# A change to a kernel

A Trainium2 kernel in raw Bass. Each change is traced through the code before it is run; then its result is given, and at the end why.

## The inputs

From the reference program:

~~~python
D_MODEL = 1024
BATCH = 1
SEQ = 256
DEPTH = 1
GRID_W = 64
CTX_LEN = 256
HG_HEADS = 4
HG_DK = 128
HG_DV = 128
GLA_HEADS = 4
GLA_DK = 64
GLA_DV = 128
GLA_GATE_RANK = 16
GLA_GATE_NORM = 16.0
HG_KW = HG_HEADS * HG_DK
HG_VW = HG_HEADS * HG_DV
GLA_KW = GLA_HEADS * GLA_DK
GLA_VW = GLA_HEADS * GLA_DV
D_MIX = HG_VW + GLA_VW
CHUNK = 64
PEER_HEADS = 8
PEER_NKEYS = 128
PEER_EXPERTS = PEER_NKEYS * PEER_NKEYS
PEER_DQ = 256
PEER_TOPK = 16
PEER_BLOCK = 128
ALPHA = (2.0 * DEPTH) ** 0.25
BETA = (8.0 * DEPTH) ** -0.25
EPS = 1e-6
LB_FLOOR = 1e-30
IN_SPLITS = (HG_KW, HG_KW, HG_KW, HG_VW, HG_VW, GLA_KW, GLA_KW, GLA_VW, GLA_VW, GLA_GATE_RANK, GLA_GATE_RANK)
D_IN = sum(IN_SPLITS)
IN_SPLIT_POINTS = [int(p) for p in np.cumsum(IN_SPLITS)[:-1]]
DEPTH_2 = 2
Q_BLOCK = 128
D_MIX_2 = D_MODEL
LRU_WIDTH = D_MIX_2 // 2
LRU_BLOCKS = 8
LRU_BLOCK_W = LRU_WIDTH // LRU_BLOCKS
CONV_W = 4
RG_C = 8.0
ATTN_WIDTH = D_MIX_2 - LRU_WIDTH
DIFF_HEADS = 4
DIFF_DH = DIFF_VDIM // 2
def setup_inputs(seed=0):
    out = dict(first_inputs(seed))
    for name, value in second_inputs(seed + 1).items():
        if name != "x":
            out[name + "_2"] = value
    return out
def setup_inputs(seed=0):
    import zlib
    import numpy as np
    out = dict(_drawn_inputs(seed))
    spreads = {}
    factors = {'ctx': 3.005,
     'c_ctx': 3.117,
     'b_ada': 3.127,
     'b_gk': 8.0,
     'hg_norm': 8.0,
     'gla_norm': 8.0,
     'ln1_g_2': 3.965,
     'ln2_g_2': 2.983,
     'gate_a_b_2': 8.0,
     'gate_x_b_2': 8.0,
     'lam_q1_2': 8.0,
     'lam_k1_2': 4.793,
     'lam_k2_2': 3.232,
     'subln_g_2': 8.0,
     'final_g_2': 2.889}
    for name, (base, spread) in spreads.items():
        noise = np.random.default_rng([zlib.crc32(name.encode()), seed]).standard_normal(out[name].shape)
        drawn = base * np.exp(spread * noise) if base else spread * noise
        out[name] = __import__('jax').numpy.asarray(drawn.astype(out[name].dtype))
    for name, factor in factors.items():
        out[name] = (out[name] * factor).astype(out[name].dtype)
    return out
~~~

## The kernel

This version passes the check below. Parts that the changes do not touch are left out, as marked.

~~~python
from contextlib import ExitStack
import numpy as np
import concourse.bass as bass
from concourse import mybir
F32 = mybir.dt.float32
I32 = mybir.dt.int32
U32 = mybir.dt.uint32
ALU = mybir.AluOpType
ACT = mybir.ActivationFunctionType
AX = mybir.AxisListType
P = 128
D = 1024
C = D // P
# ... lines 14 to 16 left out
U = 4
# ... lines 18 to 34 left out
DEPTH_2 = 2
# ... lines 36 to 50 left out
    at, out = 0, {}
# ... lines 52 to 55 left out
COLS, NVEC = column_map()
# ... lines 57 to 59 left out
        self.sem = sem
        self.base = 0
    def at(self, k):
        return self.base + k
    def passed(self, k):
        self.base += k
class Steps:
    def __init__(self, eng, count, start=0):
        self.eng, self.count, self.k, self.start = eng, count, 0, start
# ... lines 69 to 72 left out
class Core:
    def __init__(self, nc, ctx):
        self.nc, self.ctx = nc, ctx
        self.counts = {}
        self.bank = [ctx.enter_context(nc.psum_tensor(f"bank{i}", [P, 512], F32)) for i in range(8)]
        self.slot = [ctx.enter_context(nc.sbuf_tensor(f"slot{u}", [P, C, P], F32)) for u in range(U)]
        self.landed = [self.count(f"tile_landed_{u}") for u in range(U)]
# ... lines 80 to 82 left out
    def sb(self, ctx, name, shape, dt=F32):
        return ctx.enter_context(self.nc.sbuf_tensor(name, shape, dt))
    def count(self, name):
        if name not in self.counts:
            self.counts[name] = Count(self.ctx.enter_context(self.nc.semaphore(name)))
        return self.counts[name]
    def load_tile(self, sp, u, tile):
        sp.dma_start(self.slot[u][:].rearrange("p c m -> p (c m)"), tile).then_inc(self.landed[u].sem, 16)
def project(core, tiles, T, products, evacuate, next_tiles, engine="vector", done="tiles_out"):
    nc = core.nc
    used, free = core.tiles_used, core.bank_free
    rounds = T // U
    with nc.Block() as block:
        @block.sync
        def _(sp):
            if rounds > 1:
                with sp.Fori(1, rounds) as i:
                    for u in range(U):
                        sp.wait_ge(used.sem, used.at(1 - U) + i * U + u)
                        core.load_tile(sp, u, tiles(i * U + u))
            for u in range(U):
                sp.wait_ge(used.sem, used.at(T - U + u + 1))
                if next_tiles is not None:
                    core.load_tile(sp, u, next_tiles(u))
        @block.tensor
        def _(pe):
            with pe.Fori(0, rounds) as i:
                for u in range(U):
                    pe.wait_ge(core.landed[u].sem, core.landed[u].at(16) + i * 16)
                    pe.wait_ge(free.sem, free.at(u + 1) + i * U)
                    products(pe, i * U + u, u).then_inc(used.sem, 1)
# ... lines 114 to 133 left out
def norm(core, x, n, out, centre, groups, xc, sq):
# ... lines 135 to 137 left out
    scaled, shifted, own = core.count("scaled"), core.count("shifted"), core.count("norm_vector_steps")
    mean, var, std, rstd = core.bank[4], core.bank[5], core.std, core.rstd
    src = xc if centre else x
    n_scaled = C * len(groups)
    with nc.Block() as block:
        @block.tensor
        def _(pe):
            if centre:
                for c in range(C):
                    last = nc.tensor.matmul(mean[:, 0:n], core.avg[:], x[:, c, 0:n], start=(c == 0), stop=(c == C - 1))
                last.then_inc(mean_ready.sem, 1)
            for c in range(C):
                pe.wait_ge(squared.sem, squared.at(c + 1))
                last = nc.tensor.matmul(var[:, 0:n], core.avg[:], sq[:, c, 0:n], start=(c == 0), stop=(c == C - 1))
            last.then_inc(var_ready.sem, 1)
# ... lines 153 to 169 left out
        def _(act):
            for c in range(C):
                if centre:
                    act.wait_ge(centred.sem, centred.at(c + 1))
                nc.scalar.activation(sq[:, c, 0:n], src[:, c, 0:n], ACT.Square).then_inc(squared.sem, 1)
            act.wait_ge(var_ready.sem, var_ready.at(1))
            nc.scalar.activation(std[:, 0:n], var[:, 0:n], ACT.Sqrt, bias=core.col("eps", 0)).then_inc(std_ready.sem, 1)
            k = 0
            for lo, hi, gain, shift in groups:
                for c in range(C):
                    k += 1
                    if shift is not None:
                        act.wait_ge(scaled.sem, scaled.at(k))
                        nc.scalar.activation(out[:, c, lo:hi], out[:, c, lo:hi], ACT.Identity, bias=shift[:, c:c + 1])\
                            .then_inc(shifted.sem, 1)
    mean_ready.passed(1 if centre else 0)
    centred.passed(C if centre else 0)
    squared.passed(C)
    var_ready.passed(1)
    std_ready.passed(1)
# ... lines 190 to 236 stand in the diff
    soft, ls_ready, diff, keyed = (core.count(x) for x in ("softplus_ready", "log_sigmoid_ready", "key_log_ready", "keys_ready"))
    bound, lse = core.count("bounds_ready"), core.count("excess_ready")
    zf = z[:].rearrange("p s t n -> p (s t n)")
    tf = zt[:].rearrange("p s t n -> p (s t n)")
    lf = la[:].rearrange("p s t n -> p (s t n)")
# ... lines 242 to 245 left out
    with nc.Block() as block:
# ... lines 247 to 276 left out
        def _(act):
# ... lines 278 to 285 left out
            nc.scalar.activation(tf, tf, ACT.Ln, bias=one).then_inc(soft.sem, 1)
# ... lines 287 to 296 left out
            nc.scalar.activation(tf, tf, ACT.Ln, bias=one).then_inc(lse.sem, 1)
# ... lines 298 to 301 left out
def kernel_program(nc, a):
    with ExitStack() as ctx:
        core = Core(nc, ctx)
        vec = core.sb(ctx, "vec", [P, NVEC])
        const = core.sb(ctx, "const", [P, N_CONST, P])
        core.avg = core.sb(ctx, "avg", [P, P])
        core.avg_head = core.sb(ctx, "avg_head", [P, P])
        core.std = core.sb(ctx, "std", [P, L])
        core.rstd = core.sb(ctx, "rstd", [P, L])
        core.zeros = core.sb(ctx, "zeros", [P, 512])
        core.vcols = lambda name: vec[:, COLS[name][0]:COLS[name][0] + COLS[name][1]]
        core.col = lambda name, j: vec[:, COLS[name][0] + j:COLS[name][0] + j + 1]
        core.ident = const[:, 0, :]
        core.rot = const[:, 1, :]
        core.iota = const[:, 2, :]
        core.sel = const[:, 3:3 + EXPERTS, :]
        core.before = const[:, 3 + EXPERTS, :]
        core.x1 = core.sb(ctx, "x1", [P, C, N])
# ... lines 320 to 326 stand in the diff
def start(core, a, vec, const):
    nc = core.nc
    loaded, filled = core.count("start_loaded"), core.count("start_filled")
    with nc.Block() as block:
        @block.sync
        def _(sp):
            sp.dma_start(vec[:], a["vec"]).then_inc(loaded.sem, 16)
            for u in range(U):
                core.load_tile(sp, u, a["w_ada"][u])
            sp.dma_start(const[:], a["const"].rearrange("b p n -> p b n")).then_inc(loaded.sem, 16)
            sp.wait_ge(loaded.sem, 32)
        @block.vector
        def _(dve):
            nc.vector.memset(core.avg[:], 1.0 / D).then_inc(filled.sem, 1)
            nc.vector.memset(core.avg_head[:], 1.0 / P).then_inc(filled.sem, 1)
            nc.vector.memset(core.zeros[:], 0.0).then_inc(filled.sem, 1)
            dve.wait_ge(filled.sem, 3)
            dve.sem_inc(core.bank_free.sem, U)
            dve.sem_inc(core.pair_free.sem, 2)
# ... lines 346 to 354 left out
        sb = lambda name, shape, dt=F32: core.sb(ctx, name, shape, dt)
# ... lines 356 to 392 left out
def add_residual(core, a, w, moving, x, out, tmp, gate, next_tiles, load_x=None, alpha=None):
    nc = core.nc
    own = core.count("residual_gated")
# ... lines 396 to 400 left out
            def _(sp):
                sp.dma_start(x[:], load_x).then_inc(loaded.sem, 16)
                sp.wait_ge(loaded.sem, loaded.at(16))
        loaded.passed(16)
    def evacuate(dve, t, u):
        nc.vector.tensor_scalar(tmp[:, u, :], core.bank[u][:, 0:N], gate(t), None, ALU.mult).then_inc(own.sem, 1)
        dve.wait_ge(own.sem, base + t + 1)
        return nc.vector.scalar_tensor_tensor(out[:, bass.ds(t, 1), :], x[:, bass.ds(t, 1), :],
                                              1.0 if alpha is None else alpha,
                                              tmp[:, u:u + 1, :], ALU.mult, ALU.add)
    project(core, lambda t: a[w][t], C, feature_products(core, moving, 0, N), evacuate, next_tiles)
    own.passed(C)
def mixer_inputs(core, a, x, s2, z, v_a, v_b, lat, k_f, k_b, q):
# ... lines 414 to 421 stand in the diff
        loaded = core.count("mixer_loaded")
        with nc.Block() as block:
            @block.sync
            def _(sp):
                sp.dma_start(x[:], a["x"]).then_inc(loaded.sem, 16)
# ... lines 427 to 453 stand in the diff
        h = x
        def to_z(dve, t, u):
            return nc.vector.tensor_copy(s2[:, bass.ds(t, 1), :], core.bank[u][:, :].rearrange("p (o n) -> p o n", o=1))
        zz = s2
        project(core, lambda t: a["w_in"][t], 8, feature_products(core, h, 0, L), to_z, lambda u: a["w_in"][8 + u])
        own = core.count("inputs_spread")
        with nc.Block() as block:
            @block.vector
            def _(dve):
                for d in range(2):
                    for s in range(2):
                        nc.vector.tensor_copy(z[:, s, 6 * d:6 * d + 4, :], zz[:, 4 * d:4 * d + 4, s * NC:s * NC + N])\
                            .then_inc(own.sem, 1)
# ... lines 467 to 472 left out
            def _(dve):
                for k in (k_f, k_b):
                    nc.vector.tensor_copy(k[:, 0, 4:6, :], s2[:, 0:2, 0:NC]).then_inc(own.sem, 1)
                    for j in range(2):
                        nc.vector.tensor_copy(as_grid(k[:, 1, 4 + j:5 + j, :]), swap_grid(s2[:, j:j + 1, NC:L])).then_inc(own.sem, 1)
                for j in range(2):
                    nc.vector.tensor_scalar(as_grid(q[:, 4 + j:5 + j, :]), swap_grid(s2[:, 2 + j:3 + j, NC:L]), 0.125, None, ALU.mult)\
                        .then_inc(own.sem, 1)
# ... lines 481 to 499 left out
        with nc.Block() as block:
# ... lines 501 to 513 left out
            def _(dve):
# ... lines 515 to 520 left out
                for d in range(2):
                    for j in range(2):
                        dve.wait_ge(gated.sem, gated.at(2 * d + j + 1))
                        for s in range(2):
                            nc.vector.tensor_scalar(z[:, s, 6 * d + 4 + j, :], core.bank[4 + 2 * d + j][:, s * NC:s * NC + N],
                                                    core.col("b_gk", 2 * d + j), None, ALU.add).then_inc(own.sem, 1)
# ... lines 527 to 530 left out
            def _(act):
                nc.scalar.activation(q[:, 0:4, :], lat[:, 0:4, :], ACT.Copy).then_inc(core.count("queries_copied").sem, 1)
# ... lines 533 to 538 left out
def running_sums(core, la, b):
    nc = core.nc
    with ExitStack() as ctx:
        keep = core.sb(ctx, "keep", [P, 6 * N])
        filled, summed = core.count("keep_filled"), core.count("sums_ready")
        with nc.Block() as block:
            @block.vector
            def _(dve):
# ... lines 547 to 550 left out
                for s in range(2):
                    src = la[:, s, 0:6, :].rearrange("p t n -> p (t n)")
                    dst = b[:, s, 0:6, :].rearrange("p t n -> p (t n)")
                    nc.vector.tensor_tensor_scan(dst, keep[:], src, 0.0, ALU.mult, ALU.add).then_inc(summed.sem, 1)
                    src = la[:, s, 6:12, :].rearrange("p t n -> p (t n)")
                    dst = b[:, s, 6:12, :].rearrange("p t n -> p (t n)")
                    nc.vector.tensor_tensor_scan(dst[:, ::-1], keep[:], src[:, ::-1], 0.0, ALU.mult, ALU.add).then_inc(summed.sem, 1)
# ... lines 558 to 561 left out
    sb = lambda name, shape, dt=F32: core.sb(ctx, name, shape, dt)
# ... lines 563 to 618 left out
        def _(act):
            for d in range(2):
                for s in range(2):
                    act.wait_ge(gaps.sem, gaps.at(4 * d + 2 * s + 2))
                    nc.scalar.activation(end[:, s, d, :, :], end[:, s, d, :, :], ACT.Exp)
                    nc.scalar.activation(kd[:, s, 6 * d:6 * d + 6, :], kd[:, s, 6 * d:6 * d + 6, :], ACT.Exp).then_inc(decays.sem, 1)
# ... lines 625 to 658 left out
    sb = lambda name, shape, dt=F32: core.sb(ctx, name, shape, dt)
# ... lines 660 to 676 left out
        def _(sp):
            sp.dma_start(mask[:], a["mask"].rearrange("l p n -> p l n")).then_inc(loaded.sem, 16)
            sp.wait_ge(loaded.sem, loaded.at(16))
# ... lines 680 to 722 left out
        def _(act):
            for l in range(LEVELS):
                h, w = 1 << l, l % 2
                act.wait_ge(gaps.sem, gaps.at(2 * l + 2))
                for f, side, sign in ((df, 1, 1.0), (df, 0, -1.0), (db, 0, 1.0), (db, 1, -1.0)):
                    v = halves(f[:, w], h)[:, :, side, :]
                    nc.scalar.activation(v, v, ACT.Exp, scale=sign).then_inc(factors.sem, 1)
# ... lines 730 to 748 left out
def mixer_outputs(core, q, b, st, v_a, v_b, scores, o, la):
# ... lines 750 to 752 left out
    with nc.Block() as block:
        @block.scalar
        def _(act):
            for d in range(2):
                nc.scalar.activation(qd[:, d], b[:, 1, 6 * d:6 * d + 6, :], ACT.Exp).then_inc(decay.sem, 1)
        @block.vector
        def _(dve):
# ... lines 760 to 762 left out
            for g in range(4):
                dve.wait_ge(made.sem, made.at(g + 1))
                src = core.bank[g][:, :].rearrange("p (h n) -> p h n", n=N)
# ... lines 766 to 791 left out
def head_norms(core, ctx, o, lat, mix):
# ... lines 793 to 795 left out
    squared, meant, rooted, own, gated = (core.count(x) for x in ("head_squared", "head_mean", "head_root", "head_vector_steps", "head_gates"))
    with nc.Block() as block:
        @block.scalar
        def _(act):
            nc.scalar.activation(sg[:], lat[:, 4:12, :], ACT.Silu).then_inc(gated.sem, 1)
            for g in range(4):
                nc.scalar.activation(sq[:, 2 * g:2 * g + 2, :], o[:, 2 * g:2 * g + 2, :], ACT.Square).then_inc(squared.sem, 1)
            for g in range(4):
                act.wait_ge(meant.sem, meant.at(g + 1))
                nc.scalar.activation(sq[:, 2 * g:2 * g + 2, :], core.bank[g][:, :].rearrange("p (h n) -> p h n", n=N), ACT.Sqrt,
                                     bias=core.col("eps", 0)).then_inc(rooted.sem, 1)
        @block.tensor
        def _(pe):
            for g in range(4):
                pe.wait_ge(squared.sem, squared.at(g + 1))
                nc.tensor.matmul(core.bank[g][:, :], core.avg_head[:], sq[:, 2 * g:2 * g + 2, :].rearrange("p h n -> p (h n)"),
                                 start=True, stop=True).then_inc(meant.sem, 1)
# ... lines 813 to 826 left out
def retrieval(core, a):
    nc = core.nc
    with ExitStack() as ctx:
        sb = lambda name, shape, dt=F32: core.sb(ctx, name, shape, dt)
# ... lines 831 to 851 left out
        own = core.count("retrieved")
        with nc.Block() as block:
            @block.vector
            def _(dve):
                for c in range(C):
                    nc.vector.tensor_scalar(y[:, c, :], y[:, c, :], core.mod[:, 40 + c, 0:1], None, ALU.mult).then_inc(own.sem, 1)
                dve.wait_ge(own.sem, own.at(C))
                nc.vector.scalar_tensor_tensor(pre[:], core.x1[:], ALPHA, y[:], ALU.mult, ALU.add).then_inc(own.sem, 1)
        own.passed(C + 1)
        norm(core, pre, N, core.x1, True, [(0, N, core.vcols("ln_gamma1"), core.vcols("ln_beta1"))], xc, y)
def choose(core, a, qt, tt, picked):
    nc = core.nc
    with ExitStack() as ctx:
        sb = lambda name, shape, dt=F32: core.sb(ctx, f"{name}_{tt}", shape, dt)
# ... lines 866 to 880 left out
        loaded, scored, own, expd, ready, turned, kept = (
            core.count(x) for x in ("keys_loaded", "keys_scored", "choose_vector_steps", "choice_exp", "choice_ready",
                                    "choice_turned", "choice_kept"))
        with nc.Block() as block:
            @block.sync
            def _(sp):
                sp.dma_start(keys[:], a["keys"]).then_inc(loaded.sem, 16)
                sp.wait_ge(loaded.sem, loaded.at(16))
# ... lines 889 to 902 left out
            def _(dve):
# ... lines 904 to 930 left out
                nc.vector.tensor_tensor(out[:, 2], top[:], top[:, :, 0:1].broadcast_to([P, HEADS, TOPK]), ALU.subtract).then_inc(ready.sem, 1)
# ... lines 932 to 950 left out
            def _(act):
                act.wait_ge(ready.sem, ready.at(1))
                nc.scalar.activation(out[:, 2], out[:, 2], ACT.Exp).then_inc(expd.sem, 1)
# ... lines 954 to 961 left out
def spread_weights(core, ctx, picked, weights):
    nc = core.nc
    B = 4
# ... lines 965 to 967 left out
    rounds = N // (2 * B)
    iota_b = core.iota.rearrange("p (o n) -> p o n", o=1).broadcast_to([P, B, P])
    with nc.Block() as block:
        @block.vector
        def _(dve):
            dve.sem_inc(made.sem, 2)
            with dve.Fori(0, rounds) as i:
                for w in range(2):
                    t0 = i * (2 * B) + w * B
                    dve.wait_ge(made.sem, made.at(w + 1) + i * 2)
                    for j in range(B):
                        nc.vector.tensor_scalar(one_a[:, w, j, :], core.iota, picked[:, 0, bass.ds(t0 + j, 1)], None, ALU.is_equal)\
                            .then_inc(marked.sem, 1)
                        nc.vector.tensor_scalar(one_b[:, w, j, :], core.iota, picked[:, 1, bass.ds(t0 + j, 1)],
                                                picked[:, 2, bass.ds(t0 + j, 1)], ALU.is_equal, ALU.mult).then_inc(marked.sem, 1)
        @block.scalar
        def _(act):
            with act.Fori(0, rounds) as i:
                for w in range(2):
                    act.wait_ge(made.sem, made.at(2 + w + 1) + i * 2)
                    nc.scalar.activation(weights[:, bass.ds(i * (2 * B) + w * B, B), :], core.bank[w][:, :].rearrange("p (b n) -> p b n", n=P),
                                         ACT.Copy).then_inc(kept.sem, 1)
        @block.tensor
        def _(pe):
            pe.sem_inc(kept.sem, 2)
            with pe.Fori(0, rounds) as i:
                for w in range(2):
                    pe.wait_ge(marked.sem, marked.at(2 * B * (w + 1)) + i * (4 * B))
                    pe.wait_ge(kept.sem, kept.at(w + 1) + i * 2)
                    for j in range(B):
                        last = nc.tensor.matmul(core.bank[w][:, j * P:j * P + P], one_b[:, w, j, :], one_a[:, w, j, :], start=True, stop=True)
                    last.then_inc(made.sem, 1)
    marked.passed(2 * N)
    made.passed(2 * rounds + 2)
    kept.passed(2 * rounds + 2)
def zero_banks(core, pe, banks):
    for b in banks:
        core.nc.tensor.matmul(core.bank[b][:, :], core.zeros[:, 0:P], core.zeros[:, :], start=True, stop=False, skip_group_check=True)
def add_products(core, slot, moving, stop=False):
    for m in range(C):
        last = core.nc.tensor.matmul(core.bank[4 + m // 2][:, (m % 2) * N:(m % 2) * N + N], core.slot[slot][:, m, :], moving,
                                     start=False, stop=stop, skip_group_check=True)
    return last
def experts(core, ctx, a, weights, y):
    nc = core.nc
# ... lines 1013 to 1035 stand in the diff
        @block.tensor
        def _(pe):
            def dot(u, w):
# ... lines 1039 to 1055 stand in the diff
            dot(1, 1)
            wait_landed(pe, 2, k)
            pe.wait_ge(weighed.sem, weighed.at(2 * k + 1))
            add_products(core, 2, act_w[:, 0, :]).then_inc(used.sem, 1)
            wait_landed(pe, 3, k)
            pe.wait_ge(weighed.sem, weighed.at(2 * k + 2))
            add_products(core, 3, act_w[:, 1, :], stop=True).then_inc(used.sem, 1)
        @block.scalar
        def _(act):
            act.sem_inc(geled.sem, 1)
            act.wait_ge(used.sem, used.at(1))
            nc.scalar.activation(act_g[:, 0, :], core.bank[0][:, 0:N], ACT.Gelu_apprx_tanh).then_inc(geled.sem, 1)
            act.wait_ge(used.sem, used.at(2))
            nc.scalar.activation(act_g[:, 1, :], core.bank[1][:, 0:N], ACT.Gelu_apprx_tanh).then_inc(geled.sem, 1)
            with act.Fori(1, pairs) as i:
                for w in range(2):
                    act.wait_ge(used.sem, used.at(2 * w) + i * 4)
                    act.wait_ge(weighed.sem, weighed.at(w - 1) + i * 2)
                    nc.scalar.activation(act_g[:, w, :], core.bank[w][:, 0:N], ACT.Gelu_apprx_tanh).then_inc(geled.sem, 1)
        @block.vector
        def _(dve):
            def weigh(i, w):
                nc.vector.tensor_tensor(act_w[:, w, :], act_g[:, w, :],
                                        weights[:, :, bass.ds(i * 2 + w, 1)].rearrange("p t o -> p (t o)"), ALU.mult).then_inc(weighed.sem, 1)
            for w in range(2):
                dve.wait_ge(geled.sem, geled.at(w + 2))
                weigh(0, w)
            with dve.Fori(1, pairs) as i:
                for w in range(2):
# ... lines 1085 to 1090 stand in the diff
                    .then_inc(read.sem, 1)
# ... lines 1092 to 1098 stand in the diff
    with ExitStack() as ctx:
        sb = lambda name, shape, dt=F32: core.sb(ctx, name, shape, dt)
        cos = sb("cos", [P, N])
        sin = sb("sin", [P, N])
        hide = sb("hide", [P, 2, N])
        lam = sb("lam", [P, DEPTH_2, 1])
        gain = sb("gain", [P, DEPTH_2, 2, C])
        positions(core, a, cos, sin, hide, lam, gain)
        x = core.x1
        for l in range(DEPTH_2):
            m = lambda s, l=l: core.mod2[:, 48 * l + 8 * s:48 * l + 8 * s + 8, 0]
# ... lines 1110 to 1151 left out
            def _(sp):
                sp.dma_start(a["out"], core.h[:]).then_inc(stored.sem, 16)
                sp.wait_ge(stored.sem, 16)
# ... lines 1155 to 1160 left out
def positions(core, a, cos, sin, hide, lam, gain):
    nc = core.nc
    with ExitStack() as ctx:
        sb = lambda name, shape, dt=F32: core.sb(ctx, name, shape, dt)
# ... lines 1165 to 1176 left out
        loaded, own, angle, done = core.count("positions_loaded"), core.count("positions_vector_steps"), core.count("angles_ready"), core.count("sines_ready")
        with nc.Block() as block:
            @block.sync
            def _(sp):
                sp.dma_start(row[:], a["pos"].rearrange("(o n) -> o n", o=1).broadcast_to([P, N])).then_inc(loaded.sem, 16)
                sp.dma_start(col[:], a["pos_cols"]).then_inc(loaded.sem, 16)
                sp.dma_start(lv[:], a["lam_rows"].broadcast_to([P, DEPTH_2, 4, DH])).then_inc(loaded.sem, 16)
                sp.wait_ge(loaded.sem, loaded.at(48))
            @block.vector
            def _(dve):
# ... lines 1187 to 1204 left out
                for l in range(DEPTH_2):
                    pairs = lv[:, l].rearrange("p (k two) d -> p k two d", two=2)
                    ins = nc.vector.tensor_tensor(lp[:, 2 * l:2 * l + 2, :], pairs[:, :, 0, :], pairs[:, :, 1, :], ALU.mult)
                steps.then(ins)
                nc.vector.tensor_reduce(ls[:], lp[:], AX.X, ALU.add).then_inc(angle.sem, 1)
# ... lines 1210 to 1215 left out
                dve.wait_ge(done.sem, done.at(3))
# ... lines 1217 to 1221 left out
            def _(act):
                act.wait_ge(angle.sem, angle.at(1))
                nc.scalar.activation(sin[:], ang[:], ACT.Sin).then_inc(done.sem, 1)
                nc.scalar.activation(turns[:], ang[:], ACT.Abs).then_inc(done.sem, 1)
                act.wait_ge(done.sem, done.at(2))
                act.wait_ge(angle.sem, angle.at(2))
                nc.scalar.activation(ls[:], ls[:], ACT.Exp).then_inc(done.sem, 1)
                nc.scalar.activation(cos[:], turns[:], ACT.Sin, scale=-1.0, bias=core.col("halfpi", 0)).then_inc(done.sem, 1)
# ... lines 1230 to 1235 left out
def linear_recurrence(core, ctx, a, l, z, mix):
    nc = core.nc
    sb = lambda name, shape, dt=F32: core.sb(ctx, f"{name}_{l}", shape, dt)
    T = 4
# ... lines 1240 to 1247 left out
    loaded, conved, made, gated, own, act_s, v_s = (core.count(x) for x in (
        "lru_loaded", "conv_ready", "lru_products", "lru_gates", "lru_vector_steps", "lru_scalar_steps", "lru_logs_ready"))
    lamc = core.vcols(f"lru_lambda{l}")
    with nc.Block() as block:
        @block.sync
        def _(sp):
            sp.dma_start(wg[:], a["lru_gates"][l]).then_inc(loaded.sem, 16)
            sp.wait_ge(loaded.sem, loaded.at(16))
# ... lines 1256 to 1287 left out
        def _(pe):
            pe.wait_ge(loaded.sem, loaded.at(16))
            pe.wait_ge(conved.sem, conved.at(1))
            for w in range(2):
                for t in range(T):
                    nc.tensor.matmul(core.bank[2 * w + t // 2][:, (t % 2) * N:(t % 2) * N + N], wg[:, w, t, :], conv[:, t, :],
                                     start=True, stop=True).then_inc(made.sem, 1)
        @block.scalar
        def _(act):
# ... lines 1297 to 1300 left out
            for w, (out, bias) in enumerate(((r, f"gate_a_b{l}"), (i_, f"gate_x_b{l}"))):
                for t in range(T):
                    act.wait_ge(made.sem, made.at(4 * w + t // 2 * 2 + 2))
                    nc.scalar.activation(out[:, t, :], core.bank[2 * w + t // 2][:, (t % 2) * N:(t % 2) * N + N], ACT.Sigmoid,
                                         bias=core.col(bias, t)).then_inc(gated.sem, 1)
# ... lines 1306 to 1313 left out
def attention(core, ctx, a, l, z, v, mix, cos, sin, hide, lam):
    nc = core.nc
    sb = lambda name, shape, dt=F32: core.sb(ctx, f"{name}_{l}", shape, dt)
# ... lines 1317 to 1324 left out
    own, turned, roped, scored, shifted, expd, mixed, flipped, flip_kept, made, copied, squared, meant, rooted = (
        core.count(x) for x in ("att_vector_steps", "half_turned", "roped", "att_scored", "att_shifted", "att_exp", "att_mixed",
                                "att_flipped", "flip_kept", "att_made", "att_copied", "att_squared", "att_mean", "att_root"))
    with nc.Block() as block:
# ... lines 1329 to 1400 left out
        def _(act):
# ... lines 1402 to 1407 left out
            for g in range(2):
                act.wait_ge(meant.sem, meant.at(g + 1))
                nc.scalar.activation(sq[:, 2 * g:2 * g + 2, :], core.bank[6 + g][:, :].rearrange("p (h n) -> p h n", n=N), ACT.Sqrt,
                                     bias=core.col("eps", 0)).then_inc(rooted.sem, 1)
# ... lines 1412 to 1414 left out
def route(core, a, r):
    nc = core.nc
    with ExitStack() as ctx:
        sb = lambda name, shape, dt=F32: core.sb(ctx, name, shape, dt)
# ... lines 1419 to 1434 left out
        ones = sb("route_ones", [P, P])
        shares, place_rows, place_cols, first, table, ht = (r[k] for k in ("shares", "place_rows", "place_cols", "first", "table", "ht"))
        loaded, scored, own, expd, ready, turned, kept, spread, copied, ranked, flipped, flips = (core.count(x) for x in (
# ... lines 1438 to 1441 left out
            def _(sp):
                sp.dma_start(rw[:], a["router"]).then_inc(loaded.sem, 16)
                sp.wait_ge(loaded.sem, loaded.at(16))
# ... lines 1445 to 1533 left out
            def _(act):
                for q in range(4):
                    act.wait_ge(flipped.sem, flipped.at(q + 1))
                    nc.scalar.activation(ht[:, q // 2, 512 * (q % 2):512 * (q % 2) + 512], core.bank[4 + q][:, :], ACT.Copy).then_inc(flips.sem, 1)
                act.wait_ge(ready.sem, ready.at(1))
                nc.scalar.activation(e[:], e[:], ACT.Exp).then_inc(expd.sem, 1)
# ... lines 1540 to 1542 left out
def feed_forward(core, ctx, gu, down, hid, next_tiles, x, gate):
    nc = core.nc
    sg = core.sb(ctx, "silu", [P, 2, N])
    used, free = core.tiles_used, core.pair_free
    silued, ready, read = core.count("ffn_silu"), core.count("ffn_hidden"), core.count("ffn_read")
# ... lines 1548 to 1583 left out
        def _(act):
            with act.Fori(0, R1) as i:
                for w in range(2):
                    act.wait_ge(used.sem, used.at(2 * w + 1) + i * U)
                    nc.scalar.activation(sg[:, w, :], core.bank[2 * w][:, 0:N], ACT.Silu).then_inc(silued.sem, 1)
# ... lines 1589 to 1609 left out
def routed_feed_forward(core, ctx, a, x, gate):
    nc = core.nc
    sb = lambda name, shape, dt=F32: core.sb(ctx, name, shape, dt)
# ... lines 1613 to 1624 left out
    used, free = core.tiles_used, core.pair_free
    silued, ready = core.count("ffn_silu"), core.count("ffn_hidden")
    picks, gathered, xg_ready, backs, y_kept, scattered, added, offs = (core.count(n) for n in (
        "picks_ready", "tokens_gathered", "gathered_copied", "backs_ready", "outputs_kept", "outputs_scattered", "outputs_added",
        "place_offset"))
    own = core.count("round_vector_steps")
# ... lines 1631 to 1633 left out
    T = U * R
# ... lines 1635 to 1639 left out
    with nc.Block() as block:
# ... lines 1641 to 1655 left out
        def _(pe):
# ... lines 1657 to 1666 left out
            with pe.Fori(0, n_rounds(pe)) as k:
                with pe.Fori(0, R1) as i:
                    pe.wait_ge(xg_ready.sem, xg_ready.at(2) + k * 2)
                    for u in range(U):
                        pe.wait_ge(core.landed[u].sem, core.landed[u].at(16) + k * (16 * R) + i * 16)
# ... lines 1672 to 1676 left out
                for t in range(FT):
                    u = t % U
                    pe.wait_ge(core.landed[u].sem, core.landed[u].at(16 * (R1 + t // U + 1)) + k * (16 * R))
# ... lines 1680 to 1687 left out
                for s in range(4):
                    if s < 2:
                        pe.wait_ge(xg_ready.sem, xg_ready.at(2 + s + 1) + k * 2)
                    else:
                        pe.wait_ge(added.sem, added.at(2 * (s - 1)) + k * C)
# ... lines 1693 to 1697 left out
        def _(act):
# ... lines 1699 to 1704 left out
            with act.Fori(0, n_rounds(act)) as k:
                with act.Fori(0, R1) as i:
                    for w in range(2):
                        act.wait_ge(used.sem, used.at(2 * w + 1) + k * T + i * U)
                        nc.scalar.activation(sg[:, w, :], core.bank[2 * w][:, 0:M], ACT.Silu).then_inc(silued.sem, 1)
# ... lines 1710 to 1714 left out
        def _(dve):
# ... lines 1716 to 1722 left out
            with dve.Fori(0, n_rounds(dve)) as k:
# ... lines 1724 to 1726 left out
                nc.vector.tensor_tensor(off[:], core.col("partition", 0), first[:, bass.ds(k, 1)], ALU.add).then_inc(offs.sem, 1)
# ... lines 1728 to 1731 left out
                with dve.Fori(0, R1) as i:
                    for w in range(2):
                        dve.wait_ge(silued.sem, silued.at(w + 1) + k * FT + i * 2)
# ... lines 1735 to 1738 left out
                        dve.sem_inc(ready.sem, 1)
                for s in range(4):
                    dve.wait_ge(scattered.sem, scattered.at(s + 1) + k * 4)
                    for j in range(2):
                        m = 2 * s + j
                        nc.vector.scalar_tensor_tensor(x[:, m, :], core.bank[6 + s % 2][:, j * N:j * N + N], gate[:, m:m + 1], x[:, m, :],
                                                       ALU.mult, ALU.add).then_inc(added.sem, 1)
def as_columns(v):
    return np.ascontiguousarray(v.reshape(-1, P).T)
def as_tiles(w):
    k, m = w.shape
    return np.ascontiguousarray(w.reshape(k // P, P, m // P, P).transpose(2, 1, 0, 3)).reshape(m // P, P, k)
# ... lines 1751 to 1770 left out
def lay_out(x, c, ctx, c_ctx, w_ada, b_ada, w_in, w_gk2, b_gk, hg_lower_bounds, hg_norm, gla_norm,
# ... lines 1772 to 1781 left out
        at, n = COLS[name]
# ... lines 1783 to 1795 left out
    half = np.arange(P) % (DH // 2)
    put("inv_freq", (np.float32(10000.0) ** (-(2 * half).astype(np.float32) / np.float32(DH)))[:, None])
    put("one", 1.0)
    put("eps", EPS)
    put("halfpi", TWO_PI / 4)
    put("partition", np.arange(P, dtype=np.float32)[:, None])
    for l in range(DEPTH_2):
        for name, v in (("ada_b", ada_b_2), ("ln1_g", ln1_g_2), ("ln2_g", ln2_g_2), ("conv_w", conv_w_2), ("conv_b", conv_b_2),
                        ("gate_a_b", gate_a_b_2), ("gate_x_b", gate_x_b_2), ("lru_lambda", lru_lambda_2), ("subln_g", subln_g_2)):
# ... lines 1805 to 1811 stand in the diff
    hq, hff, hfb, hi, hg, gq, gk, gv, gg = (w[:, at[i]:at[i + 1]] for i in range(9))
    a["w_in"] = as_tiles(np.concatenate([hff, hfb, gk, gq, hq, hg, gg, hi, gv], axis=1))
    a["w_rank"] = np.ascontiguousarray(w[:, at[9]:at[11]].reshape(C, P, 32).transpose(1, 0, 2))
    a["w_gk2"] = np.ascontiguousarray(w_gk2[0].transpose(1, 0, 2))
    a["w_out"] = as_tiles(w_out[0])
    a["w_query"] = as_tiles(peer_w_query[0])
    a["keys"] = np.ascontiguousarray(peer_sub_keys[0].transpose(2, 0, 1))
    a["peer_u"] = np.ascontiguousarray(peer_u[0].reshape(P, P, C, P).transpose(0, 3, 2, 1)).reshape(P, P, D)
    a["peer_v"] = peer_v[0].reshape(P, P, D)
    a["w_in_2"] = np.concatenate([as_tiles(w_in_2[l]) for l in range(DEPTH_2)])
# ... lines 1822 to 1824 left out
        for w_, src in enumerate((gate_a_w_2, gate_x_w_2)):
# ... lines 1826 to 1851 left out
~~~

## The check

Each version is built for the chip and then run in the instruction-level simulator with its race detector on. The run must end, and the outputs must be finite and agree with the reference within bounds. A version can fail by a data race, a semaphore race, a deadlock, NaN or inf, wrong values, a read of memory that it has not written, or a refusal by the build. The simulator fills memory that was never written with NaN and refuses most reads of bytes that still belong to an earlier tile.

## Change 1, to the kernel above

~~~diff
--- before.py
+++ after.py
@@ -190,47 +190,91 @@
     own.passed(1)
     scaled.passed(n_scaled)
     shifted.passed(sum(C for g in groups if g[3] is not None))
-def modulation(core, tiles, T, lhs_cols, n, bias, out, next_tiles):
+def modulation(core, a):
     nc = core.nc
     used = core.tiles_used
-    rounds = T // U
-    added = core.count("modulation_added")
-    with nc.Block() as block:
-        @block.sync
-        def _(sp):
-            with sp.Fori(1, rounds) as i:
+    S = 6
+    summed, column, added, silued, own = (core.count(n) for n in ("mod_rows_summed", "mod_columns_made", "mod_added", "vector_silu", "mod_vector_steps"))
+    with ExitStack() as ctx:
+        cs = core.sb(ctx, "cs", [P, C, 2])
+        acc = core.sb(ctx, "acc", [P, 2, 2, D])
+        ones = core.sb(ctx, "ones_col", [P, 2])
+        with nc.Block() as block:
+            @block.sync
+            def _(sp):
+                with sp.Fori(1, S * C // U) as i:
+                    for u in range(U):
+                        sp.wait_ge(used.sem, used.at(1 - U) + i * U + u)
+                        core.load_tile(sp, u, a["w_ada"][i * U + u])
                 for u in range(U):
-                    sp.wait_ge(used.sem, used.at(1 - U) + i * U + u)
-                    core.load_tile(sp, u, tiles(i * U + u))
-            for u in range(U):
-                sp.wait_ge(used.sem, used.at(T - U + u + 1))
-                core.load_tile(sp, u, next_tiles(u))
-        @block.tensor
-        def _(pe):
-            with pe.Fori(0, rounds) as i:
-                for u in range(U):
-                    pe.wait_ge(core.landed[u].sem, core.landed[u].at(16) + i * 16)
+                    sp.wait_ge(used.sem, used.at(S * C - U + u + 1))
+                    core.load_tile(sp, u, a["w_in"][u])
+            @block.scalar
+            def _(act):
+                nc.scalar.activation(cs[:].rearrange("p c n -> p (c n)"), core.vcols("c"), ACT.Silu).then_inc(silued.sem, 1)
+                nc.scalar.activation(core.c2s[:].rearrange("p c n -> p (c n)"), core.vcols("c_2"), ACT.Silu).then_inc(silued.sem, 1)
+            def round_(dve, i, vectors, s0):
+                k = 0
+                for w in range(2):
+                    if not isinstance(i, int):
+                        dve.wait_ge(column.sem, column.at(w + 1) + i * 2 - 2)
                     for c in range(C):
-                        last = nc.tensor.matmul(core.bank[0][:, bass.ds((i * U + u) * n, n)], core.slot[u][:, c, :],
-                                                lhs_cols[:, c, 0:n], start=(c == 0), stop=(c == C - 1))
-                    last.then_inc(used.sem, 1)
-        @block.vector
-        def _(dve):
-            dve.wait_ge(used.sem, used.at(T))
-            nc.vector.tensor_tensor(out[:, :, :], core.bank[0][:, 0:T * n].rearrange("p (t n) -> p t n", n=n),
-                                    bias, ALU.add).then_inc(added.sem, 1)
-    used.passed(T)
-    added.passed(1)
+                        t = w * C + c
+                        dve.wait_ge(core.landed[t % U].sem, core.landed[t % U].at(16 * (t // U + 1)) + i * (16 * 4))
+                        src = core.slot[t % U][:].rearrange("p c m -> p (c m)")
+                        for j in range(vectors):
+                            if c > 0:
+                                dve.wait_ge(own.sem, own.at(s0 + k - vectors + 1) + i * (16 * vectors))
+                            if c == 0:
+                                ins = nc.vector.tensor_scalar(acc[:, w, j, :], src, cs[:, c, j:j + 1], None, ALU.mult)
+                            else:
+                                ins = nc.vector.scalar_tensor_tensor(acc[:, w, j, :], src, cs[:, c, j:j + 1], acc[:, w, j, :], ALU.mult, ALU.add)
+                            ins.then_inc(own.sem, 1)
+                            k += 1
+                        dve.wait_ge(own.sem, own.at(s0 + k) + i * (16 * vectors))
+                        dve.sem_inc(used.sem, 1)
+                    dve.sem_inc(summed.sem, 1)
+            @block.vector
+            def _(dve):
+                nc.vector.memset(ones[:], 1.0).then_inc(added.sem, 1)
+                dve.wait_ge(silued.sem, silued.at(1))
+                round_(dve, 0, 2, 0)
+                with dve.Fori(1, S // 2) as i:
+                    round_(dve, i, 1, 16)
+                dve.wait_ge(column.sem, column.at(S))
+                nc.vector.tensor_tensor(core.mod[:, 0:16, :], core.bank[0][:, 0:32].rearrange("p (t n) -> p t n", n=2),
+                                        core.vcols("b_ada")[:, 0:16].rearrange("p (t n) -> p t n", n=1).broadcast_to([P, 16, 2]), ALU.add)\
+                    .then_inc(added.sem, 1)
+                nc.vector.tensor_tensor(core.mod[:, 16:48, 0], core.bank[1][:, 0:32], core.vcols("b_ada")[:, 16:48], ALU.add)\
+                    .then_inc(added.sem, 1)
+                dve.wait_ge(added.sem, added.at(3))
+                nc.vector.tensor_scalar(core.mod[:, 8:16, :], core.mod[:, 8:16, :], 1.0, None, ALU.add).then_inc(added.sem, 1)
+                nc.vector.tensor_scalar(core.mod[:, 32:40, 0], core.mod[:, 32:40, 0], 1.0, None, ALU.add).then_inc(added.sem, 1)
+            @block.tensor
+            def _(pe):
+                pe.wait_ge(added.sem, added.at(1))
+                for w in range(2):
+                    pe.wait_ge(summed.sem, summed.at(w + 1))
+                    for m in range(C):
+                        for j in range(2):
+                            t = 2 * (w * C + m) + j
+                            last = nc.tensor.matmul(core.bank[0][:, t:t + 1], acc[:, w, j, m * P:m * P + P], ones[:, 0:1], start=True, stop=True)
+                    last.then_inc(column.sem, 1)
+                with pe.Fori(1, S // 2) as i:
+                    for w in range(2):
+                        pe.wait_ge(summed.sem, summed.at(w + 1) + i * 2)
+                        for m in range(C):
+                            last = nc.tensor.matmul(core.bank[1][:, bass.ds((i - 1) * (2 * C) + w * C + m, 1)], acc[:, w, 0, m * P:m * P + P], ones[:, 0:1],
+                                                    start=True, stop=True)
+                        last.then_inc(column.sem, 1)
+    used.passed(S * C)
+    silued.passed(2)
+    summed.passed(S)
+    column.passed(S)
+    added.passed(5)
+    own.passed(32 + 32)
     for u in range(U):
-        core.landed[u].passed(16 * rounds)
-def silu_vector(core, x, out):
-    nc = core.nc
-    done = core.count("vector_silu")
-    with nc.Block() as block:
-        @block.scalar
-        def _(act):
-            nc.scalar.activation(out, x, ACT.Silu).then_inc(done.sem, 1)
-    done.passed(1)
+        core.landed[u].passed(16 * S * C // U)
 def gates(core, z, la, k_f, k_b, zt, lb):
     nc = core.nc
     own_a, own_v = core.count("gates_scalar_steps"), core.count("gates_vector_steps")
@@ -320,7 +364,9 @@
         core.mod = core.sb(ctx, "mod", [P, 48, 2])
         core.mod2 = core.sb(ctx, "mod2", [P, DEPTH_2 * 48, 1])
         core.h = core.sb(ctx, "h", [P, C, N])
+        core.c2s = core.sb(ctx, "c2s", [P, C, 1])
         start(core, a, vec, const)
+        modulation(core, a)
         first_mixer(core, a)
         retrieval(core, a)
         second_block(core, a)
@@ -414,8 +460,6 @@
     nc = core.nc
     with ExitStack() as ctx:
         sb = lambda name, shape, dt=F32: core.sb(ctx, name, shape, dt)
-        cs = sb("cs", [P, C, 2])
-        c2s = sb("c2s", [P, C, 1])
         rank_w = sb("rank_w", [P, C, 32])
         gk2 = sb("gk2", [16, 2, 256])
         rank = sb("rank", [16, 2, L])
@@ -427,27 +471,7 @@
                 sp.dma_start(rank_w[:], a["w_rank"]).then_inc(loaded.sem, 16)
                 sp.dma_start(gk2[:], a["w_gk2"]).then_inc(loaded.sem, 16)
                 sp.wait_ge(loaded.sem, loaded.at(48))
-            @block.scalar
-            def _(act):
-                done = core.count("vector_silu")
-                nc.scalar.activation(cs[:].rearrange("p c n -> p (c n)"), core.vcols("c"), ACT.Silu).then_inc(done.sem, 1)
-                nc.scalar.activation(c2s[:].rearrange("p c n -> p (c n)"), core.vcols("c_2"), ACT.Silu).then_inc(done.sem, 1)
         loaded.passed(48)
-        core.count("vector_silu").passed(2)
-        bias = core.vcols("b_ada").rearrange("p (t n) -> p t n", n=1).broadcast_to([P, 48, 2])
-        modulation(core, lambda t: a["w_ada"][t], 48, cs, 2, bias, core.mod, lambda u: a["ada_w_2"][u])
-        o0 = COLS["ada_b0"][0]
-        mb = sb("mb", [P, DEPTH_2 * 48, 1])
-        copied = core.count("mod_copied")
-        with nc.Block() as block:
-            @block.vector
-            def _(dve):
-                for l in range(DEPTH_2):
-                    nc.vector.tensor_copy(mb[:, 48 * l:48 * l + 48, 0], core.vcols(f"ada_b{l}")).then_inc(copied.sem, 1)
-                nc.vector.tensor_scalar(core.mod[:, 8:16, :], core.mod[:, 8:16, :], 1.0, None, ALU.add).then_inc(copied.sem, 1)
-                nc.vector.tensor_scalar(core.mod[:, 32:40, :], core.mod[:, 32:40, :], 1.0, None, ALU.add).then_inc(copied.sem, 1)
-        copied.passed(4)
-        modulation(core, lambda t: a["ada_w_2"][t], DEPTH_2 * 48, c2s, 1, mb[:], core.mod2, lambda u: a["w_in"][u])
         gain = [core.mod[:, 8:16, j] for j in range(2)]
         shift = [core.mod[:, 0:8, j] for j in range(2)]
         norm(core, x, L, x, True, [(0, NC, gain[1], shift[1]), (NC, L, gain[0], shift[0])], x, s2)
@@ -1013,23 +1037,38 @@
     T = P
     act_g = core.sb(ctx, "act_g", [P, 2, N])
     act_w = core.sb(ctx, "act_w", [P, 2, N])
+    side = core.sb(ctx, "side", [P, 2, C, P])
     used = core.tiles_used
-    dots, geled, weighed, read = core.count("expert_dots"), core.count("expert_gelu"), core.count("expert_weighed"), core.count("expert_sums")
+    geled, weighed, read = core.count("expert_gelu"), core.count("expert_weighed"), core.count("expert_sums")
+    side_landed = [core.count(f"ada_landed_{w}") for w in range(2)]
+    side_used, side_added = core.count("ada_used"), core.count("ada_added")
     pairs = T // 2
+    SIDE = DEPTH_2 * 48
+    side_rounds = SIDE // 2
+    ada = a["ada_w_2"]
     def wait_landed(pe, u, k):
         pe.wait_ge(core.landed[u].sem, core.landed[u].at(16) + k * 16)
+    def load_side(sp, w, tile):
+        sp.dma_start(side[:, w].rearrange("p c m -> p (c m)"), tile).then_inc(side_landed[w].sem, 16)
     with nc.Block() as block:
         @block.sync
         def _(sp):
-            def refill(i, last):
+            def refill(i, last, with_side):
                 order = (a["peer_v"][i * 2 - 1], a["peer_u"][i * 2 + 1], a["peer_v"][i * 2],
                          a["peer_v"][i * 2 + 1] if last else a["peer_u"][i * 2 + 2])
                 for u, tile in enumerate(order):
                     sp.wait_ge(used.sem, used.at(u - 3) + i * 4)
                     core.load_tile(sp, u, tile)
-            with sp.Fori(1, pairs - 1) as i:
-                refill(i, False)
-            refill(pairs - 1, True)
+                    if with_side and u % 2:
+                        sp.wait_ge(side_used.sem, side_used.at(u // 2 - 1) + i * 2)
+                        load_side(sp, u // 2, ada[i * 2 + u // 2])
+            for w in range(2):
+                load_side(sp, w, ada[w])
+            with sp.Fori(1, side_rounds) as i:
+                refill(i, False, True)
+            with sp.Fori(side_rounds, pairs - 1) as i:
+                refill(i, False, False)
+            refill(pairs - 1, True, False)
             sp.wait_ge(used.sem, used.at(2 * T))
             for u in range(U):
                 core.load_tile(sp, u, a["w_in_2"][u])
@@ -1039,17 +1078,27 @@
                 for c in range(C):
                     last = nc.tensor.matmul(core.bank[w][:, 0:N], core.slot[u][:, c, :], core.h[:, c, :], start=(c == 0), stop=(c == C - 1))
                 last.then_inc(used.sem, 1)
-            zero_banks(core, pe, range(4, 8))
-            wait_landed(pe, 0, 0)
-            dot(0, 0)
-            with pe.Fori(0, pairs - 1) as i:
+            def round_(i, with_side):
                 for w, (su, sv) in enumerate(((1, 2), (3, 0))):
                     wait_landed(pe, su, i)
                     pe.wait_ge(geled.sem, geled.at(w + 1) + i * 2)
                     dot(su, 1 - w)
+                    if with_side:
+                        pe.wait_ge(side_landed[w].sem, side_landed[w].at(16) + i * 16)
+                        for c in range(C):
+                            last = nc.tensor.matmul(core.bank[2][:, bass.ds(i * 2 + w, 1)], side[:, w, c, :], core.c2s[:, c, :],
+                                                    start=(c == 0), stop=(c == C - 1))
+                        last.then_inc(side_used.sem, 1)
                     wait_landed(pe, sv, i + (1 if sv == 0 else 0))
                     pe.wait_ge(weighed.sem, weighed.at(w + 1) + i * 2)
                     add_products(core, sv, act_w[:, w, :]).then_inc(used.sem, 1)
+            zero_banks(core, pe, range(4, 8))
+            wait_landed(pe, 0, 0)
+            dot(0, 0)
+            with pe.Fori(0, side_rounds) as i:
+                round_(i, True)
+            with pe.Fori(side_rounds, pairs - 1) as i:
+                round_(i, False)
             k = pairs - 1
             wait_landed(pe, 1, k)
             pe.wait_ge(geled.sem, geled.at(2 * k + 1))
@@ -1085,6 +1134,10 @@
                     dve.wait_ge(geled.sem, geled.at(w + 2) + i * 2)
                     dve.wait_ge(used.sem, used.at(2 * w - 1) + i * 4)
                     weigh(i, w)
+            dve.wait_ge(side_used.sem, side_used.at(SIDE))
+            for l in range(DEPTH_2):
+                nc.vector.tensor_tensor(core.mod2[:, 48 * l:48 * l + 48, 0], core.bank[2][:, 48 * l:48 * l + 48], core.vcols(f"ada_b{l}"), ALU.add)\
+                    .then_inc(side_added.sem, 1)
             dve.wait_ge(used.sem, used.at(2 * T))
             for b in range(4):
                 nc.vector.tensor_copy(y[:, 2 * b:2 * b + 2, :], core.bank[4 + b][:, :].rearrange("p (m n) -> p m n", n=N))\
@@ -1092,7 +1145,9 @@
     used.passed(2 * T)
     for u in range(U):
         core.landed[u].passed(16 * (2 * T // U))
-    for s, k in ((geled, T + 1), (weighed, T), (read, 4)):
+    for w in range(2):
+        side_landed[w].passed(16 * side_rounds)
+    for s, k in ((geled, T + 1), (weighed, T), (read, 4), (side_used, SIDE), (side_added, DEPTH_2)):
         s.passed(k)
 def second_block(core, a):
     nc = core.nc
@@ -1805,7 +1860,7 @@
             put(f"{name}{l}", as_columns(v[l]))
     a["vec"] = vec
     a["const"], a["mask"] = constants()
-    a["w_ada"] = as_tiles(w_ada[0])
+    a["w_ada"] = np.ascontiguousarray(w_ada[0].reshape(C, P, 6, D).transpose(2, 0, 1, 3)).reshape(6 * C, P, D)
     a["ada_w_2"] = np.concatenate([as_tiles(ada_w_2[l]) for l in range(DEPTH_2)])
     w = w_in[0]
     at = np.cumsum([0, 512, 512, 512, 512, 512, 256, 256, 512, 512, 16, 16])
~~~

### Trace

1. Hunks in order.
- `modulation` is rewritten: `cs`, `acc` (16 KiB) and `ones_col` scoped to it, banks 0 and 1, semaphores `mod_rows_summed`, `mod_columns_made`, `mod_added`, `vector_silu`, `mod_vector_steps`, plus `used` and `landed`. `silu_vector` goes.
- `kernel_program`: permanent `c2s` [P, 8, 1]; `modulation` called after `start`.
- `mixer_inputs`: drops `cs`, `c2s`, `mb`, the Silu block, both old modulations and the two +1 steps.
- `experts`: `side` [P, 2, C, P] (8 KiB), `side_landed[0..1]`, `side_used`, `side_added`, bank 2 columns 0..95; sync and PE loops split at 48; DVE adds into `mod2`.
- `lay_out`: `w_ada` becomes 48 tiles [P, D], index s*C + c.

2. Layout against arithmetic. `reshape(C, P, 6, D).transpose(2, 0, 1, 3)` gives tile s*8+c with element [p, d] = w[c*128+p, s*1024+d]. `load_tile` writes it flat, and `src` reads it flat. The DVE forms acc[p, w, j, d] = sum over c of src*cs[p, c, j], with s = 2i+w. The matmul with lhsT `acc[:, w, j, m*P:m*P+P]` and `ones[:, 0:1]` sums over p, so output partition q is column s*1024+m*128+q. Bank 0 column 2*(w*8+m)+j matches `(t n)` with n=2. Bank 1 column (i-1)*16+w*8+m covers 0..31, matching `mod[:, 16:48, 0]`. The values agree with the old product.

3. Tile arrival and reuse. Round 0: t=0 waits `landed[0]` at 16, t=4 at 32, t=15 waits `landed[3]` at 64. Round 1 adds 64, and round 2 ends at 64+128=192. The passed value is 16*48//4=192. Sync in trip i=1, u=0 waits `used` at -3+4=1, and trip 11, u=3 waits 44. The four w_in loads wait 45..48. `dve.sem_inc(used.sem, 1)` comes after `own.at(s0 + k)`, so both readers of the slot have completed. One load per slot semaphore is in flight, which meets the warning about two DMAs sharing one semaphore.

4. The `own` counts. Round 0, vectors=2: at w=0, c=1, j=0, k=2, the wait is 1; the tile's end wait of 2 already covered both writes. Its last wait is 32. Round 1 with s0=16: first tile ends at 16+1+16=33, last at 48. Round 2 ends at 16+16+32=64. The passed value is 64. The Trainium skill says a same-engine read after write needs a semaphore, and each in-place `acc` step has one.

5. Can the DVE overwrite `acc` while PE reads it? In trip 1, w=0 waits `column` at 1+2-2=1, w=1 at 2; trip 2 waits 3 and 4. PE increments on the last matmul of each (i, w), and matmuls complete in program order. PE itself waits `summed` 1, 2, then 3..6, each raised after the `own` wait. Round 0 skips the column wait, rightly, since `acc` is fresh. There is no cycle: PE's column k needs only summed k and the memset's `added` 1.

6. Tail of the block. `added`: memset gives 1 (PE waits it), the two bias adds give 2 and 3, waited before the in-place +1 steps, ending at 5. `column.at(S)`=6 orders the PSUM reads after every matmul. Each add has one PSUM input. Separate columns with start and stop in one bank are safe, because the start flag clears bits and not data. `silued.at(1)` covers `cs`; `c2s` is first read blocks later.

7. Is unwritten `mod[:, 16:48, 1]` read? The +1 on 32:40 was narrowed to index 0, the first norm takes j in 0..1 only from 0:16, and retrieval reads `core.mod[:, 40 + c, 0:1]`. The mixer's residual gate and the second gain argument are in lines left out; the printed readers are safe.

8. What did the removed block supply? `loaded` still counts three DMAs, 48. The old chain prefetched ada_w_2 and then w_in; now `modulation` prefetches w_in directly, and `project` waits `landed.at(16)` above base 192. `used` is 48 with base 48. `mod_copied` waits have gone with their producers. `mod2` was formerly left without +1, and the new add leaves it likewise.

9. `experts`, sync side. Before the loops, tiles 0 and 1 go to side 0 and 1. Trip 1, u=1 waits `side_used` at -1+2=1, then loads ada[2]; u=3 waits 2 and loads ada[3]. Trip 47 loads 94 and 95. The rest runs over 48..62, then 63 by hand, so the peer tile order is unchanged.

10. `experts`, PE side. Trip i=0, w=0: dot of slot 1 (used 2), side 0 waits 16, eight matmuls into bank 2 column 0, `side_used`=1. w=1: slot 3 dot, column 1, `side_used`=2. Trip 47 waits 16+752=768, the passed 16*48, and writes columns 94 and 95. Loops 0..47 and 48..62, then k=63, reproduce 0..62 and the tail.

11. Could the new sync waits block? At trip 1, u=1, sync needs side_used 1. PE reaches it after dot(1), whose operands landed and whose `geled` wait precedes it as before; side 0 was loaded without waiting. At u=3 it needs 2, and the intervening add_products on slot 2 was loaded earlier. After side column 1, PE waits for slot 0's peer_v[1], issued at u=0. The order never turns back on itself.

12. Bank 2: dots use 0 and 1, sums 4..7, so no other start flag clears its bits during an eight-matmul group. The DVE waits `side_used` 96 and then reads columns 0..95 with PE finished there. The operand sizes are legal: K=128, M=128, N=1, all fp32. `mod2` consumers run in `second_block`, after this block.

13. Space. `acc` lives only in modulation, when little else does. `side` adds 8 KiB beside `weights`, apparently [P, 256, 128] at 128 KiB in fp32. Visible company: slots 16, x1 8, h 8, constants and vectors near 15, y 8, picked 3, act_g and act_w 4, side 8: near 198 KiB of about 208. Whether `one_a`/`one_b` (8) or `xc` and `pre` are also live stands in lines left out (831 to 851), so the total cannot be formed.

14. Weighing. No ordering, count or index fault follows from the printed lines. The riskiest new access is the refill of `side` under PE reads, closed by `sp.wait_ge(side_used.sem, side_used.at(u // 2 - 1) + i * 2)`; the reuse of `acc` is closed by the `column` wait. The remaining doubt is SBUF space in `experts`, then unseen readers of `mod`. A pass is the forecast, with a build refusal for space the main alternative.

Verdict before the run: it passes the check (chance of passing: 77 in 100).

### Result

The version passed the check.

## Why change 1 passed

A near version read memory that it had not written, or went out of bounds:

~~~text
RuntimeError: Attempt to read data for sbuf tensor mod (id: 18) accessed memory that's partially uninitialized
~~~

From that version to this one:

~~~diff
--- before.py
+++ after.py
@@ -250,5 +250,5 @@
                 dve.wait_ge(added.sem, added.at(3))
                 nc.vector.tensor_scalar(core.mod[:, 8:16, :], core.mod[:, 8:16, :], 1.0, None, ALU.add).then_inc(added.sem, 1)
-                nc.vector.tensor_scalar(core.mod[:, 32:40, :], core.mod[:, 32:40, :], 1.0, None, ALU.add).then_inc(added.sem, 1)
+                nc.vector.tensor_scalar(core.mod[:, 32:40, 0], core.mod[:, 32:40, 0], 1.0, None, ALU.add).then_inc(added.sem, 1)
             @block.tensor
             def _(pe):
~~~

The easiest place to break was the narrowed store into `core.mod`. The old `modulation` wrote the whole `out[:, :, :]`, 48 by 2, so the old `+1` on `core.mod[:, 32:40, :]` read written bytes. The new one makes both vectors only for the first 16 columns. Columns 16 to 47 get index 0 alone, from `core.mod[:, 16:48, 0]`. Index 1 there is never written.

The line that keeps it right is `core.mod[:, 32:40, 0], core.mod[:, 32:40, 0], 1.0`. The near version kept `core.mod[:, 32:40, :]` on both sides, so it read eight index-1 columns that nothing had stored. Its message names sbuf tensor `mod` as partially uninitialized, and this is the only line that differs. The rule is the check's: a version can fail by a read of memory that it has not written.

Printed later readers keep to the written part: `gain` and `shift` take `j` only from 0:16, and `retrieval` reads `core.mod[:, 40 + c, 0:1]`. Readers in left-out lines ran clean in the simulator.

The reuse of `acc` is held by `column.at(w + 1) + i * 2 - 2`, and that of `side` by `side_used.at(u // 2 - 1) + i * 2`. Removing either wait is not run.

On a chip. No chip run of this version is shown, and a pass in the simulator leaves that open.

The trace in hindsight. The forecast was right. Step 7 decided it: it asked whether `mod[:, 16:48, 1]` is read and closed on the +1 "narrowed to index 0", the very line that the near version lacks. Step 14 nonetheless named the refill of `side` as riskiest.

One clause of step 8 is false: it says that "`mod_copied` waits have gone", but the diff removes no wait on that semaphore, only its increments and `copied.passed(4)`. Recounted: `own` ends at 32 + 16 + 16 = 64, `landed` passes 16*48//4 = 192, and `side_landed` ends at 16 + 47*16 = 768.

Steps 7 and 13 rested partly on left-out lines. The pass settles both for this build and run: no unseen reader touched the unwritten half, and the space sufficed. Step 13's sum near 198 KiB includes estimates that the printed code does not confirm.

To carry over. When a rewrite stores only part of a buffer that was formerly written whole, check every later read of it, in-place updates such as a `+1` included, against the index range now written.
